# A change to a kernel

A Trainium2 kernel in raw Bass. Each change is traced through the code before it is run; then its result is given, and at the end why.

## The inputs

From the reference program:

~~~python
D_MODEL = 1024
BATCH = 1
SEQ = 512
DEPTH = 2
N_MIXERS = 2
N_MLA = (DEPTH + 1) // 2
N_HGRN = DEPTH // 2
MLA_HEADS = 8
MLA_Q_LORA = 512
MLA_KV_LORA = 256
MLA_NOPE = 128
MLA_ROPE = 64
MLA_V = 128
ROPE_BASE = 10000.0
ATTN_BLOCK = 128
HGRN_HEADS = 8
HGRN_DK = D_MODEL // HGRN_HEADS
HGRN_DV = D_MODEL // HGRN_HEADS
HGRN_CHUNK = 32
D_FF = 4 * D_MODEL
EPS = 1e-6
CHUNK = 64
Q_BLOCK = 128
A_HEADS = 8
A_LAT = 128
IDX_HEADS = 8
IDX_DIM = 64
TOPK_MAX = 256
A_Q_COLS = A_HEADS * A_LAT
A_IN_COLS = A_Q_COLS + A_LAT + IDX_HEADS * IDX_DIM + IDX_DIM + IDX_HEADS
B_HEADS = D_MODEL // 256
B_DK = D_MODEL // B_HEADS
B_DV = 2 * B_DK
B_IN_COLS = 2 * D_MODEL + 2 * (B_HEADS * B_DV)
D_FF_2 = 2816
CONV_W = 3
N_A = (DEPTH + N_MIXERS - 1) // N_MIXERS
N_B = DEPTH // N_MIXERS
_drawn_inputs = setup_inputs
def setup_inputs(seed=0):
    out = dict(first_inputs(seed))
    for name, value in second_inputs(seed + 1).items():
        if name != "x":
            out[name + "_2"] = value
    return out
def setup_inputs(seed=0):
    import zlib
    import numpy as np
    out = dict(_drawn_inputs(seed))
    spreads = {}
    factors = {'hgrn_lb_logits': 7.977,
     'norm_mix_g_2': 3.666,
     'norm_ffn_g_2': 5.184,
     'a_q_g_2': 8.0,
     'a_k_g_2': 8.0,
     'a_iq_g_2': 8.0,
     'a_ik_g_2': 8.0,
     'b_out_g_2': 8.0,
     'f_conv_b_2': 8.0}
    for name, (base, spread) in spreads.items():
        noise = np.random.default_rng([zlib.crc32(name.encode()), seed]).standard_normal(out[name].shape)
        drawn = base * np.exp(spread * noise) if base else spread * noise
        out[name] = __import__('jax').numpy.asarray(drawn.astype(out[name].dtype))
    for name, factor in factors.items():
        out[name] = (out[name] * factor).astype(out[name].dtype)
    return out
~~~

## The kernel

This version passes the check below. Parts that the changes do not touch are left out, as marked.

~~~python
from contextlib import ExitStack
import numpy as np
import concourse.bass as bass
from concourse import mybir
F32 = mybir.dt.float32
F32R = mybir.dt.float32r
I32 = mybir.dt.int32
ALU = mybir.AluOpType
ACT = mybir.ActivationFunctionType
P = 128
T = 512
TB = T // P
D = 1024
DC = D // P
RING = 4
# ... lines 16 to 19 left out
MLA_HEADS, MLA_Q, MLA_KV, MLA_NOPE, MLA_ROPE, MLA_V = 8, 512, 256, 128, 64, 128
# ... lines 21 to 25 left out
DSA_HEADS, DSA_LAT, IDX_HEADS, IDX_DIM = 8, 128, 8, 64
# ... lines 27 to 29 left out
RET_HEADS, RET_DK, RET_DV = 4, 256, 512
# ... lines 31 to 67 left out
class Signal:
    def __init__(self, sem, per=1, credit=0):
        self.sem, self.per, self.credit = sem, per, credit
    def at(self, j, i=0):
        return self.sem, i * self.per + (j + 1 + self.credit)
class Slab:
    def __init__(self, kc, units, parts, across=False):
        self.kc, self.units, self.parts, self.across = kc, units, parts, across
        self.loads = len(parts(0))
class Stage:
    def __init__(self, before, turns, slabs):
        self.turns, self.slabs = turns, slabs
        self.per = sum(s.units for s in slabs)
        assert turns == 1 or (self.per % RING == 0 and len(slabs) % 2 == 0)
        self.base = before.end if before else 0
        self.end = self.base + turns * self.per
        self.slab_base = before.slab_end if before else 0
        self.slab_end = self.slab_base + turns * len(slabs)
        self.loads_base = before.loads_end if before else [0, 0]
        self.loads_per = [0, 0]
        self.first, at = [], 0
        self.loaded_at = []
        for q, s in enumerate(slabs):
            self.first.append(at)
            at += s.units
            self.loads_per[self.slot(q)] += s.loads
            self.loaded_at.append(self.loads_per[self.slot(q)])
        self.loads_end = [b + turns * n for b, n in zip(self.loads_base, self.loads_per)]
        self.before_last = before.slabs[-1].units if before else 0
    def slot(self, q):
        return (self.slab_base + q) % 2
    def bank(self, j):
        return (self.base + j) % RING
# ... lines 101 to 114 left out
def turns(eng, n, body):
# ... lines 116 to 127 left out
def program(nc, x, positions, norm_gains, mla_w_in, mla_q_norm, mla_kv_norm, mla_w_uq, mla_w_ukv, mla_w_o, hgrn_w_in,
# ... lines 129 to 131 left out
    with ExitStack() as ctx:
        def sb(name, width, dt=F32, parts=P):
            return ctx.enter_context(nc.sbuf_tensor(name, [parts, width], dt))
        def sem(name):
            return ctx.enter_context(nc.semaphore(name))
        def signal(name, per=1, credit=0):
            return Signal(sem(name), per, credit)
# ... lines 139 to 141 left out
        def shared(name, per=1, turns=1):
            s, used = shared_sems.get(name) or (sem(name), 0)
            shared_sems[name] = s, used + per * turns
            return Signal(s, per, used)
        def tile(t, c, width=T):
            return t[:, bass.ds(c * width, width)]
# ... lines 148 to 151 left out
        a_hi, a_lo = sb("a_hi", DC * T, F32R), sb("a_lo", DC * T, F32R)
        g_hi, g_lo = sb("g_hi", DC * T, F32R), sb("g_lo", DC * T, F32R)
        acc = sb("acc", DC * T)
        F = sb("F", 20 * T)
# ... lines 156 to 161 left out
        zero, halves, three = tab["small"][:, 3:4], tab["small"][:, 4:6], tab["small"][:, 6:7]
# ... lines 163 to 176 left out
        log_ms, rstd = tile(F, 2), tile(F, 3)
        tmp = [tile(F, 4), tile(F, 5)]
        psum = [ctx.enter_context(nc.psum_tensor(f"proj{b}", [P, T], F32)) for b in range(RING)]
        aux = [ctx.enter_context(nc.psum_tensor(f"aux{b}", [P, T], F32)) for b in range(4)]
# ... lines 181 to 184 left out
        at = 0
# ... lines 186 to 244 left out
        MLA_TURN = 4
# ... lines 246 to 260 left out
        st_mla = [stage(1, turn_slabs(t)) for t in range(0, MLA_HEADS, MLA_TURN)]
# ... lines 262 to 265 left out
        st_mla_o = square_out(mla_w_o[0])
# ... lines 267 to 276 left out
        o1 = DSA_HEADS * DSA_LAT
# ... lines 278 to 311 left out
        this, following, final = (lambda i: i), (lambda i: i + 1), (lambda i: RET_HEADS - 1)
# ... lines 313 to 320 left out
        bank_free = [sem(f"bank_free{b}") for b in range(RING)]
# ... lines 322 to 339 left out
        class Norm:
            squares = groups_done = 0
            def __init__(self, chunks, turns=1, groups=1, matrix=ones, size=None, bank=aux[0]):
                self.chunks, self.per, self.gper = chunks, chunks * groups, groups
                self.matrix, self.bank, self.size = matrix, bank, size or chunks * P
                self.base, self.gbase = Norm.squares, Norm.groups_done
                Norm.squares += turns * self.per
                Norm.groups_done += turns * groups
# ... lines 348 to 369 left out
            def root(self, act, g=0, i=0, users=None, to=rstd):
# ... lines 371 to 374 left out
                act.activation(log_ms, self.bank[:], ACT.Ln, bias=eps, scale=1.0 / self.size).then_inc(log_ready.sem, 1)
# ... lines 376 to 378 left out
                act.activation(to, log_ms, ACT.Exp, scale=-0.5).then_inc(rstd_ready.sem, 1)
            def ready(self, g=0, i=0):
                return rstd_ready.sem, i * self.gper + self.gbase + g + 1
        class AddedNorm(Norm):
            def __init__(self, chunks, total, tiles=None, load=False):
                super().__init__(chunks)
                self.total, self.running, self.tiles, self.load = total, aux[1][:], tiles or sq, load
# ... lines 386 to 422 left out
        class RoundedSum(Norm):
            def __init__(self, turns, size, total, high, low, one):
                super().__init__(RET_DV // P, turns=turns, size=size)
                self.total, self.running = total, aux[1][:]
                self.high, self.low, self.one = high, low, one
                self.high_ready, self.low_ready = shared("sum_high", 1, turns), shared("sum_low", 1, turns)
# ... lines 429 to 457 left out
        class Split:
            def __init__(self, per, turns=1, tiles=tmp):
                self.whole, self.high, self.low = (shared(f"split_{k}", per, turns) for k in ("whole", "hi", "lo"))
                self.tiles = tiles
# ... lines 462 to 471 left out
        def open_unit(pe, st, j, i):
            pe.wait_ge(lo_split, st.done(j, i))
            if st.base + j >= RING:
                pe.wait_ge(bank_free[st.bank(j)], st.uses(j, i))
        def unit_chunk(pe, st, j, k, kc, hi, lo, k0=0, used=None):
            r = st.bank(j)
            w = slice(k * P, k * P + P)
# ... lines 479 to 484 left out
            elif used:
# ... lines 486 to 492 left out
        def units_together(pe, st, js, pre, i):
            for j in js:
                open_unit(pe, st, j, i)
            for k in range(DC):
                w = slice(k * P, k * P + P)
# ... lines 498 to 503 left out
                for j in js:
                    r = st.bank(j)
                    last = pe.matmul(psum[r][:], w_hi[r][:, w], tile(a_lo, k), start=False, stop=k == DC - 1)
# ... lines 507 to 525 left out
        class LateNorm:
            def __init__(self, gain_name, gain_at, total, tiles=None, load=False):
                self.norm = AddedNorm(DC, total, tiles, load)
                self.high, self.low = shared("late_hi", DC), shared("late_lo", DC)
                self.gain = (gain_name, gain_at)
            def column(self, c):
                return gain(self.gain[0], self.gain[1] + c)
            def act(self, act, h_at, to=rstd):
                for c in range(DC):
                    act.wait_ge(*h_at(c))
                    act.activation(tile(a_hi, c), tile(hT, c), ACT.Identity, bias=zero,
                                   scale=self.column(c)).then_inc(self.high.sem, 1)
# ... lines 538 to 543 left out
            def rest(self, dve, c, src=lambda c: tile(hT, c)):
                dve.wait_ge(*self.high.at(c))
                dve.scalar_tensor_tensor(tile(a_lo, c), src(c), self.column(c), tile(a_hi, c).bitcast(F32),
# ... lines 547 to 559 left out
        class PostNorm:
            def __init__(self, gain_at, total, load=False):
                self.norm = LastDirect(DC, total, load=load)
                self.scaled, self.added = shared("post_scaled", DC), shared("post_added", DC)
                self.gain_at = gain_at
                self.rstd, self.scaled_in = aux[0][:], aux[3][:]
            def root(self, act):
                self.norm.root(act, to=self.rstd)
            def dve(self, dve, then=None):
                dve.wait_ge(*self.norm.ready())
                for c in range(DC + 1):
                    if c < DC:
                        if c:
                            dve.wait_ge(*self.added.at(c - 1))
                        dve.scalar_tensor_tensor(self.scaled_in, tile(acc, c), gain("norm", self.gain_at + c), self.rstd,
                                                 ALU.mult, ALU.mult).then_inc(self.scaled.sem, 1)
                        dve.wait_ge(*self.scaled.at(c))
                        dve.tensor_tensor(tile(hT, c), tile(hT, c), self.scaled_in, ALU.add).then_inc(self.added.sem, 1)
# ... lines 578 to 584 stand in the diff
                s = lambda k: shared(f"attn_{k}", n, turns)
                self.scores, self.masked, self.exped, self.inverted, self.normed, self.turned, self.turned_out = (
                    s(k) for k in ("scores", "masked", "exped", "inverted", "normed", "turned", "turned_out"))
                self.biased = s("biased") if row_scale else self.masked
                self.out = shared("attn_out", heads, turns)
                self.out_hi = shared("attn_out_hi", heads, turns)
                self.out_lo = shared("attn_out_lo", heads, turns)
            def s_bank(self, s, i):
                return aux[s % RING] if s % RING < 2 else psum[(self.following[i] + s % RING - 2) % RING]
            def t_bank(self, t, i):
# ... lines 595 to 616 stand in the diff
                        for kb in range(b + 1):
                            last = pe.matmul(self.o_bank(hh, i)[:, b * P:b * P + P], values(hh, kb),
                                             self.pt[t % 2][:, kb * P:kb * P + P], start=kb == 0, stop=kb == b)
                        if b == TB - 1:
                            last.then_inc(self.out.sem, 1)
            def dve(self, dve, i, bias, out_lo, out_hi):
                for s in range(self.n + 6):
                    if s < self.n:
                        w, r = self.keys(s), slice(s % RING, s % RING + 1)
                        dve.wait_ge(*self.scores.at(s, i))
                        plain_wait(dve, s % RING)
                        dve.tensor_tensor_reduce(self.pr[s % RING][:, 0:w], self.s_bank(s, i)[:, 0:w], bias(s), -self.scale,
                                                 -GONE, ALU.add, ALU.min, row_min[:, r]).then_inc(self.masked.sem, 1)
                        if self.row_scale:
                            dve.wait_ge(*self.masked.at(s, i))
                            dve.tensor_scalar(row_bias[:, r], row_min[:, r], self.row_scale(s)[0], None,
                                              ALU.mult).then_inc(self.biased.sem, 1)
                    t = s - 1
                    if 0 <= t < self.n:
                        w, r = self.keys(t), slice(t % RING, t % RING + 1)
                        dve.wait_ge(*self.exped.at(t, i))
                        dve.reciprocal(row_inv[:, r], row_sum[:, r]).then_inc(self.inverted.sem, 1)
# ... lines 639 to 646 stand in the diff
            def act(self, act, i, out_hi):
                for s in range(self.n + 5):
                    t = s - 3
                    if 0 <= t < self.n:
                        w = self.keys(t)
                        act.wait_ge(*self.turned.at(t, i))
                        act.copy(self.pt[t % 2][:, 0:w], self.t_bank(t, i)[:, 0:w]).then_inc(self.turned_out.sem, 1)
                    if s < self.n:
                        w, r = self.keys(s), slice(s % RING, s % RING + 1)
                        act.wait_ge(*self.biased.at(s, i))
                        act.activation(self.pr[s % RING][:, 0:w], self.pr[s % RING][:, 0:w], ACT.Exp,
# ... lines 658 to 665 stand in the diff
            return tab[table][:, (TB - 1 - b) * P:T]
        def turn_block(pe, bank, src):
            for b in range(TB):
                last = pe.transpose(bank[:, b * P:b * P + P], src[:, b * P:b * P + P], ident[:])
            return last
        pre_mla = LateNorm("norm", 0, tile(F, 12), sq + [tmp[0]] + [tile(F, 8 + k) for k in range(4)], load=True)
        x_bank = [aux[0], aux[2], aux[3]]
        x_turn = lambda c: x_bank[c % 3][:]
# ... lines 674 to 692 stand in the diff
                self.l, self.st = l, st_mlp[l]
                self.pre = LateNorm("norm", 32 * l + 16, tile(F, 8), [tile(F, 10 + k) for k in range(DC - 1)])
                self.split = Split(DC, self.st.turns)
                self.factor, self.factor_ready = tile(F, 6), shared("mlp_factor_ready")
                self.post = PostNorm(32 * l + 24, tile(F, 9))
                self.relu = [aux[2][:], aux[3][:]]
                self.square = [aux[0][:], aux[1][:]]
            def pe(self, pe):
                def block(i, first):
                    if first:
                        units_together(pe, self.st, range(3), self.pre, i)
                    for j in range(3 if first else 0, DC):
                        unit(pe, self.st, j, DC, a_hi, a_lo, i)
                        if first and j == 3:
                            self.pre.norm.sum(pe)
                    for m in range(DC):
                        unit(pe, self.st, DC + m, DC, g_hi, g_lo, i,
                             ready=(lambda k: self.split.low.at(k, i)) if m == 0 else None)
                turns_from(pe, self.st.turns, block)
# ... lines 712 to 714 left out
            def act(self, act, h_at):
                self.pre.act(act, h_at)
                act.activation(self.factor, log_ms, ACT.Exp, scale=-1.0).then_inc(self.factor_ready.sem, 1)
                def block(i):
                    for j in range(DC):
                        emptied(act, self.st, j, i)
                        self.split.free(act, j, i)
                        act.activation(self.square[j % 2], self.relu[j % 2],
                                       ACT.Square).then_inc(self.split.whole.sem, 1)
                        act.wait_ge(*self.split.whole.at(j, i))
                        act.copy(tile(g_hi, j), self.square[j % 2]).then_inc(self.split.high.sem, 1)
                turns(act, self.st.turns, block)
                for c in range(DC):
                    emptied(act, self.st, DC + c, self.st.turns - 1)
                    self.post.norm.square(act, tile(acc, c), c)
                self.post.root(act)
            def dve(self, dve, then=None):
                self.pre.adds(dve)
                def block(i, first, last):
                    for j in range(DC + 1):
                        if j < DC:
                            bank = arrived(dve, self.st, j, i)
                            if first:
                                dve.tensor_scalar(self.relu[j % 2], bank[:], 0.0, None,
                                                  ALU.max).then_inc(*taken(self.st, j))
                            else:
                                dve.scalar_tensor_tensor(self.relu[j % 2], bank[:], 0.0, rstd, ALU.max,
                                                         ALU.mult).then_inc(*taken(self.st, j))
                        if j >= 1:
                            dve.wait_ge(*self.split.high.at(j - 1, i))
                            dve.tensor_tensor(tile(g_lo, j - 1), self.square[(j - 1) % 2],
                                              tile(g_hi, j - 1).bitcast(F32), ALU.subtract).then_inc(self.split.low.sem, 1)
                    if first:
                        dve.wait_ge(*self.factor_ready.at(0))
                    for m in range(DC):
                        bank = arrived(dve, self.st, DC + m, i)
                        if first:
                            dve.tensor_tensor(tile(acc, m), bank[:], self.factor, ALU.mult).then_inc(*taken(self.st, DC + m))
                        else:
                            dve.tensor_tensor(tile(acc, m), bank[:], tile(acc, m), ALU.add).then_inc(*taken(self.st, DC + m))
                        if last and m >= 2:
                            self.post.norm.add(dve, m - 1)
                block(0, True, False)
                with dve.Fori(1, self.st.turns - 1) as i:
                    block(i, False, False)
                block(self.st.turns - 1, False, True)
                self.post.dve(dve, then)
        class OutProj:
            def __init__(self, st, hi, lo, post):
                self.st, self.hi, self.lo, self.post = st, hi, lo, post
# ... lines 765 to 784 left out
            def dve(self, dve, then):
                for m in range(1, DC - 1):
                    self.post.norm.add(dve, m)
                emptied(dve, self.st, DC - 1)
                self.post.dve(dve, then)
        out_mla = OutProj(st_mla_o, a_hi, a_lo, post_mla)
# ... lines 791 to 800 left out
        hg_f_ready, hg_k_ready, hg_logf_ready, hg_b_ready, hg_d_ready, hg_d2_ready = (
            signal(f"hg_{n}_ready") for n in ("f", "k", "logf", "b", "d", "d2"))
        hg_e_ready = signal("hg_e_ready", 4)
        hg_q_ready, hg_sig_ready, hg_gate_ready = (signal(f"hg_{n}_ready") for n in ("q", "sig", "gate"))
        hg_rel_ready, hg_dec_ready = signal("hg_rel_ready", 2), signal("hg_dec_ready", 2)
        hg_cleared = signal("hg_cleared")
        hg_scores, hg_masked = signal("hg_scores"), signal("hg_masked")
        hg_v_turned, hg_v_ready, hg_k_turned, hg_kT_ready = (
            signal(f"hg_{n}") for n in ("v_turned", "v_ready", "k_turned", "kT_ready"))
        hg_u, hg_state_ready = signal("hg_u"), signal("hg_state_ready", HG_N - 1)
        hg_o = signal("hg_o")
        hg_squares, hg_log, hg_rstd = r_square, r_log, r_col
        hg_ytok = tmp[1]
        hg_summed, hg_logged, hg_rooted, hg_scaled, hg_y_turned = (
            signal(f"hg_{n}") for n in ("summed", "logged", "rooted", "scaled", "y_turned"))
        first_halves, half_high = signal("first_halves"), signal("half_high")
# ... lines 817 to 834 left out
        idx_ready, key_gained, key_ready = signal("idx_ready", 2), signal("key_gained"), signal("key_ready")
        c_turned, c_ready = signal("c_turned"), signal("c_ready")
        wi_ready, wi_scaled = signal("wi_ready"), signal("wi_scaled")
        r_sums, r_ready, r_factors = (signal(n) for n in ("r_sums", "r_ready", "r_factors"))
        rel_ready, rel_taken, rel_scaled, rel_first, rel_added = (
            signal(n) for n in ("rel_ready", "rel_taken", "rel_scaled", "rel_first", "rel_added"))
        dsa_bias_ready = signal("dsa_bias_ready")
        DSA_TURN = 4
        DSA_COLS = DSA_TURN * TB
        n_dq = Norm(DSA_TURN, groups=DSA_HEADS // DSA_TURN, size=DSA_LAT, bank=aux[2])
        q_ln_ready, q_rough_ready = (signal(f"q_{n}_ready", DSA_HEADS // DSA_TURN) for n in ("ln", "rough"))
        q_step = signal("q_step", 5)
# ... lines 847 to 853 left out
        class Ffn:
            def __init__(self, l):
                self.l = l
                self.pre = LateNorm("ffn", DC * l, tile(F, 14), load=l == 1)
                self.u = [[tile(F, 6 + 2 * s + r) for r in range(2)] for s in range(2)]
                self.x = [[aux[2 * s + r][:] for r in range(2)] for s in range(2)]
                self.parts = []
                for k, (st, first, size) in enumerate(st_ffn[l]):
                    self.parts.append((st, first, size, Split(size, st.turns), shared("ffn_tap2", 2 * size, st.turns),
                                       shared("ffn_tap1", 2 * size, st.turns), shared("ffn_tap0", 2 * size, st.turns),
                                       shared("ffn_silu", size, st.turns)))
                self.last = st_ffn[l][-1]
# ... lines 866 to 868 left out
            def pe(self, pe):
                for st, first, size, split, *_ in self.parts:
                    def block(i, start):
                        start = start and first == 0
                        if start:
                            unit(pe, st, 0, DC, a_hi, a_lo, i, ready=self.pre.low.at)
                            unit(pe, st, 1, DC, a_hi, a_lo, i)
                            self.pre.norm.sum(pe)
                        for j in range(2 if start else 0, 2 * size):
                            unit(pe, st, j, DC, a_hi, a_lo, i)
                        unit_pair(pe, st, 2 * size, size, g_hi, g_lo, i, lambda c: split.low.at(c, i))
                        for m in range(2, DC):
                            unit(pe, st, 2 * size + m, size, g_hi, g_lo, i)
                    turns_from(pe, st.turns, block)
            def act(self, act, h_at):
                self.pre.act(act, h_at)
                l = self.l
                for st, first, size, split, tap2, tap1, tap0, silu in self.parts:
                    def block(i):
                        for j in range(size):
                            for s in range(2):
                                c = i * DC + first + j + s * FF2C
                                u = self.u[s][j % 2]
                                emptied(act, st, 2 * j + s, i)
                                act.activation(u, self.x[s][j % 2], ACT.Identity, bias=conv_col(l, 3, c),
                                               scale=conv_col(l, 2, c)).then_inc(tap2.sem, 1)
                                if s == 0:
                                    act.wait_ge(*tap0.at(2 * j, i))
                                    act.activation(self.x[0][j % 2], u, ACT.Silu).then_inc(silu.sem, 1)
                            act.wait_ge(*split.whole.at(j, i))
                            act.copy(tile(g_hi, j), self.x[1][j % 2]).then_inc(split.high.sem, 1)
                    turns(act, st.turns, block)
            def dve(self, dve, then=None):
                dve.wait_ge(*self.pre.norm.ready())
                l = self.l
                for st, first, size, split, tap2, tap1, tap0, silu in self.parts:
                    def block(i):
# ... lines 906 to 909 left out
                        for j in range(size):
                            for s in range(2):
                                u, x, n = self.u[s][j % 2], self.x[s][j % 2], 2 * j + s
                                bank = arrived(dve, st, n, i)
                                dve.tensor_tensor(x, bank[:], rstd, ALU.mult).then_inc(*taken(st, n))
# ... lines 915 to 962 left out
        block = ctx.enter_context(nc.Block())
# ... lines 964 to 995 left out
        def _(pool):
# ... lines 997 to 1007 left out
            def key_scaled():
                pool.wait_ge(*key_gained.at(0))
                pool.wait_ge(*n_key.ready())
                pool.tensor_tensor(dsa_kT, dsa_kT, rstd, ALU.mult).then_inc(key_ready.sem, 1)
# ... lines 1012 to 1031 left out
            for st in stages:
                def split(i):
                    for q, s in enumerate(st.slabs):
                        pool.wait_ge(loaded[st.slot(q)], st.loaded(q, i))
                        v = raw_view(st.slot(q), s)
                        for m in range(s.units):
# ... lines 1038 to 1042 left out
                            elif st.base + j >= RING:
                                pool.wait_ge(unit_done, st.done(j - RING, i))
# ... lines 1045 to 1053 left out
                            if n:
                                first = pool.tensor_scalar(hi[:, 0:n], src[:, 0:n], 1.0, 0.0, ALU.mult, ALU.add)
                            if halves_apart:
                                first.then_inc(half_high.sem, 1)
                                pool.wait_ge(*half_high.at(0))
                                pool.tensor_tensor(lo[:, 0:n], src[:, 0:n], hi[:, 0:n].bitcast(F32), ALU.subtract)
                                pool.wait_ge(unit_done, st.done(j - RING, i))
# ... lines 1061 to 1076 left out
        def _(act):
# ... lines 1078 to 1129 left out
            def hg_gates(i):
# ... lines 1131 to 1137 left out
                act.activation(hg_e[1], hg_d, ACT.Exp, scale=-1.0).then_inc(hg_e_ready.sem, 1)
# ... lines 1139 to 1146 left out
            def hg_normed(i):
# ... lines 1148 to 1153 left out
                act.activation(hg_log[:], hg_squares[:], ACT.Ln, bias=eps, scale=1.0 / P).then_inc(hg_logged.sem, 1)
                act.wait_ge(*hg_logged.at(0, i))
                act.activation(hg_rstd[:], hg_log[:], ACT.Exp, scale=-0.5).then_inc(hg_rooted.sem, 1)
# ... lines 1157 to 1180 left out
            def iq_root(n, h0, h1):
                act.wait_ge(sq_used.sem, n.base + n.chunks)
                act.activation(by_head(iq_log[:], h0, h1), by_head(iq_cols, h0, h1), ACT.Ln, bias=eps,
                               scale=1.0 / IDX_DIM).then_inc(log_ready.sem, 1)
                act.wait_ge(log_ready.sem, n.gbase + 1)
                act.activation(by_head(iq_rstd[:], h0, h1), by_head(iq_log[:], h0, h1), ACT.Exp,
                               scale=-0.5).then_inc(rstd_ready.sem, 1)
# ... lines 1188 to 1195 left out
            def rel_scale(r):
# ... lines 1197 to 1201 left out
                act.activation(idx_rel[r % 4][:, 0:w], idx_rel[r % 4][:, 0:w], ACT.Identity, bias=zero,
                               scale=wi_tok[:, c:c + 1]).then_inc(rel_scaled.sem, 1)
            for g in range(3):
                emptied(act, st_dsa, IQ_UNIT[g])
                n_iq.square(act, idx_q[g], g)
                if g == 1:
                    act.wait_ge(*r_sums.at(0))
                    act.activation(r_log[:], r_cols, ACT.Ln, bias=eps, scale=1.0 / D).then_inc(r_ready.sem, 1)
# ... lines 1210 to 1220 left out
            act.activation(r_square[:], r_log[:], ACT.Exp, scale=-1.0).then_inc(r_ready.sem, 1)
            act.activation(r_col[:], r_log[:], ACT.Exp, scale=-0.5).then_inc(r_ready.sem, 1)
            act.wait_ge(*r_ready.at(2))
            act.activation(r_square[:], r_square[:], ACT.Identity, bias=zero, scale=1.0 / DSA_LAT).then_inc(r_factors.sem, 1)
            act.activation(r_col[:], r_col[:], ACT.Identity, bias=zero, scale=0.5).then_inc(r_factors.sem, 1)
            emptied(act, st_dsa, C_UNIT)
            n_key.square(act, dsa_cT, 0)
            act.activation(dsa_kT, dsa_cT, ACT.Identity, bias=zero, scale=qk_gain[:]).then_inc(key_gained.sem, 1)
            act_block = lambda t, g, b: t[:, g * DSA_COLS:(g + 1) * DSA_COLS].rearrange("p (c b) -> p c b", b=TB)[:, :, b:b + 1]
            def q_root(g):
# ... lines 1231 to 1233 left out
                for b in range(TB):
                    last = act.activation(act_block(q_ms[:], g, b), act_block(aux[2], g, b), ACT.Identity, bias=eps,
                                          scale=r_square[:, b:b + 1])
# ... lines 1237 to 1240 left out
                act.activation(q_rough[:, s], q_log[:, s], ACT.Exp, scale=-0.5).then_inc(q_rough_ready.sem, 1)
# ... lines 1242 to 1268 left out
            for g in range(DSA_HEADS // DSA_TURN):
                at_dsa[g].act(act, 0, lambda hh, g=g: tile(g_hi, g * DSA_TURN + hh))
            ffn[0].act(act, lambda c: (bank_free[st_dsa_o.bank(c)], st_dsa_o.uses(c) + 1))
            pre_ret.act(act, ffn[0].h_at)
            def ret_head(st, i, h, last):
                early = 2 if last else RV
                for b in range(ret_wide):
                    act.wait_ge(*ret_v_done.at(b, h))
                    act.activation(ret_v_hi[b], psum[st.bank(b)][:], ACT.Identity, bias=zero,
                                   scale=ret_cols[:, b:b + 1]).then_inc(ret_v_high.sem, 1)
# ... lines 1279 to 1306 left out
        @block.vector
        def _(dve):
# ... lines 1309 to 1334 left out
            def take_c(c):
                unit_of = c if c < 4 else KV_UNIT + c - 4
                bank = arrived(dve, st_mla_in, unit_of)
                dve.tensor_tensor(mla_c[c], bank[:], mla_factor, ALU.mult).then_inc(*taken(st_mla_in, unit_of))
# ... lines 1339 to 1365 left out
            step(dve.tensor_scalar(iqk_halves[:], halves, iqk_gain[:], None, ALU.mult))
            def normed_c(n, gain_name, first, count_c):
                dve.wait_ge(*n.ready())
                for c in range(count_c + 1):
                    if c < count_c:
                        s_c.free(dve, first + c)
                        dve.scalar_tensor_tensor(s_c.tiles[(first + c) % 2], mla_c[first + c], gain(gain_name, c), mla_rstd,
                                                 ALU.mult, ALU.mult).then_inc(s_c.whole.sem, 1)
                    if c >= 1:
                        k = first + c - 1
                        s_c.rest(dve, tile(g_lo, k), tile(g_hi, k), k)
            def rotate(st, j, dst, done):
                bank = arrived(dve, st, j)
                dve.tensor_tensor(tmp[0], bank[:], rope_cos, ALU.mult)
                for r in range(0, P, MLA_ROPE // 2):
                    here = slice(r, r + MLA_ROPE // 2)
                    other = r ^ (MLA_ROPE // 2)
                    last = dve.tensor_tensor(tmp[1][here, :], bank[other:other + MLA_ROPE // 2, :], rope_sin[here, :], ALU.mult)
                last.then_inc(*taken(st, j))
                emptied(dve, st, j)
                dve.tensor_tensor(dst, tmp[0], tmp[1], ALU.add).then_inc(done.sem, 1)
            dve.wait_ge(*sin_ready.at(1))
# ... lines 1388 to 1395 stand in the diff
            normed_c(n_ckv, "mla_kv", 4, 2)
            dve.wait_ge(tables_in, TABLES_IN)
            dve.wait_ge(*s_c.low.at(5))
            def mla_heads(st, i):
# ... lines 1400 to 1406 stand in the diff
            out_mla.dve(dve, mlp[0].pre)
            mlp[0].dve(dve, pre_hg)
            pre_hg.adds(dve)
            dve.memset(hg_a, 0.0).then_inc(hg_cleared.sem, 1)
            dve.wait_ge(*hg_cleared.at(0))
            dve.wait_ge(*pre_hg.norm.ready())
            by_chunk = lambda t: t.rearrange("p (n c) -> p n c", n=HG_N)
# ... lines 1414 to 1491 left out
            for r in range(2):
                there = slice(r * IDX_DIM, (r + 1) * IDX_DIM)
# ... lines 1494 to 1498 left out
            for r in (1, 0):
                dve.scalar_tensor_tensor(idx_keys[r], idx_k, iqk_halves[:, r:r + 1], rstd, ALU.mult,
# ... lines 1501 to 1505 left out
            for h in range(IDX_HEADS):
# ... lines 1507 to 1510 left out
                dve.scalar_tensor_tensor(dsa_bias[1][:, 0:2 * P], idx_rel[h % 4][:, 0:2 * P], wi_tok[:, c:c + 1],
                                         dsa_bias[1][:, 0:2 * P] if h else causal("admissible", 1), ALU.mult,
# ... lines 1513 to 1515 left out
            for b in range(1, TB):
                w = (b + 1) * P
                score = dsa_bias[b][:, 0:w]
                dve.wait_ge(*(rel_added.at((b - 1) * IDX_HEADS - 1) if b > 1 else rel_first.at(IDX_HEADS - 1)))
                rounds = TOPK // 8
                for n in range(rounds):
                    dve.max(top8[:], score)
                    dve.drain()
                    dve.match_replace(score, top8[:], score, GONE)
                    dve.drain()
                dve.tensor_scalar(score, score, GONE / 2, NEG, ALU.is_gt, ALU.mult).then_inc(dsa_bias_ready.sem, 1)
            dve.wait_ge(*dsa_bias_ready.at(TB - 2))
            for g in range(DSA_HEADS // DSA_TURN):
                dve.wait_ge(*n_dq.ready(g))
                at_dsa[g].dve(dve, 0, lambda t: dsa_bias[t % TB][:, 0:(t % TB + 1) * P] if t % TB else causal("admissible", 0),
                              lambda hh, g=g: tile(g_lo, g * DSA_TURN + hh), lambda hh, g=g: tile(g_hi, g * DSA_TURN + hh))
# ... lines 1532 to 1540 left out
            for table in (ret_cos, ret_sin):
                dve.tensor_tensor(table[:], table[:], rstd, ALU.mult).then_inc(ret_factors.sem, 1)
            dve.tensor_copy(ret_factor[:], rstd).then_inc(ret_factors.sem, 1)
# ... lines 1544 to 1561 left out
            def ret_head(st, i, h, last):
# ... lines 1563 to 1605 left out
                def scaled(m):
                    dve.scalar_tensor_tensor(ret_raw[m], ret_raw[m], gain("ret_out", h * RV + m), rstd, ALU.mult,
# ... lines 1608 to 1657 left out
        @block.tensor
        def _(pe):
# ... lines 1660 to 1669 left out
            unit(pe, st_mla_in, 0, DC, a_hi, a_lo, ready=pre_mla.low.at)
            unit(pe, st_mla_in, 1, DC, a_hi, a_lo)
# ... lines 1672 to 1675 left out
            unit(pe, st_mla_in, 2, DC, a_hi, a_lo)
            unit(pe, st_mla_in, 3, DC, a_hi, a_lo)
            n_cq.sum(pe, 0)
            n_cq.sum(pe, 1)
            unit(pe, st_mla_in, KR_UNIT, DC, a_hi, a_lo)
            n_cq.sum(pe, 2)
            n_cq.sum(pe, 3)
            unit(pe, st_mla_in, KV_UNIT, DC, a_hi, a_lo)
            unit(pe, st_mla_in, KV_UNIT + 1, DC, a_hi, a_lo)
            n_ckv.sum(pe, 0)
            def mla_heads(st, i):
                def values():
                    pe.wait_ge(lo_split, st.done(VALUES))
                    r, kc = st.bank(VALUES), MLA_KV // P
                    for b in range(TB):
                        for k in range(kc):
                            w = slice(k * T, (k + 1) * T)
# ... lines 1693 to 1697 left out
                for j in range(st.per):
                    if i and j == RING - 1:
                        pe.wait_ge(*at_mla.out_lo.at(MLA_TURN - 1, i - 1))
                    if j == VALUES:
                        values()
                    elif j not in KEYS:
                        unit(pe, st, j, MLA_Q // P, g_hi, g_lo, ready=s_c.low.at if j == 0 else None)
                        if i == 0 and j == 0:
                            n_ckv.sum(pe, 1)
                    else:
# ... lines 1708 to 1722 stand in the diff
            pe.wait_ge(tables_in, TABLES_IN)
            out_mla.pe(pe, lambda k: at_mla.out_lo.at(k))
            mlp[0].pe(pe)
            def hg_units(js, i):
                for j in js:
                    unit(pe, st_hg, j, DC, a_hi, a_lo, i)
            def hg_inside(i):
                pe.wait_ge(*hg_rel_ready.at(1, i))
                for g in range(TB):
                    s = slice(g * P, g * P + P)
# ... lines 1733 to 1739 left out
            def hg_outer(i):
# ... lines 1741 to 1743 left out
                def outer(g):
                    for c in range(HG_G):
                        t = slice(c * HG_CHUNK, (c + 1) * HG_CHUNK)
                        s = slice(g * P, g * P + P)
# ... lines 1748 to 1753 left out
            def hg_output(i):
                pe.wait_ge(*hg_state_ready.at(HG_N - 2, i))
                for g in range(TB):
                    s = slice(g * P, g * P + P)
                    pe.matmul(aux[0][:, s], hg_a[:, s], hg_v[:, s], start=g == 0, stop=True, skip_group_check=True)
                for n in range(1, HG_N):
                    g, c = n // HG_G, n % HG_G
                    there = slice(c * HG_CHUNK, (c + 1) * HG_CHUNK)
                    t = slice(n * HG_CHUNK, (n + 1) * HG_CHUNK)
# ... lines 1763 to 1769 left out
            pre_hg.sum_in_unit(pe, st_hg, 3, a_hi, a_lo)
            hg_units((0, 1), 1)
            open_unit(pe, st_hg, 2, 1)
            for k in range(DC // 2):
                unit_chunk(pe, st_hg, 2, k, DC, a_hi, a_lo)
            hg_inside(0)
            hg_keys(0)
            for k in range(DC // 2, DC):
                unit_chunk(pe, st_hg, 2, k, DC, a_hi, a_lo)
# ... lines 1779 to 1782 left out
            def hg_head(i):
# ... lines 1784 to 1786 left out
                for k in range(DC):
                    if k == DC // 2 - 1:
                        hg_turn(i - 1)
                    unit_chunk(pe, st_hg, 1, k, DC, a_hi, a_lo)
# ... lines 1791 to 1824 left out
            pre_dsa.sum_in_unit(pe, st_dsa, IK_UNIT, a_hi, a_lo)
# ... lines 1826 to 1840 left out
            for k in range(DC):
                if k == 2:
# ... lines 1843 to 1847 left out
                    for c in range(3):
                        n_iq.sum_tokens(pe, c, lambda b, c=c: 64 + b * IDX_HEADS + 2 * c, halves)
                if k == 5:
                    n_ik.sum(pe, 0)
                unit_chunk(pe, st_dsa, IQ_UNIT[3], k, DC, a_hi, a_lo)
            open_unit(pe, st_dsa, C_UNIT, 0)
            for k in range(DC):
                unit_chunk(pe, st_dsa, C_UNIT, k, DC, a_hi, a_lo)
                if k == 2:
                    emptied(pe, st_dsa, IQ_UNIT[3])
                    pe.wait_ge(*wi_ready.at(0))
                    n_iq_last.sum_tokens(pe, 0, lambda b: 64 + b * IDX_HEADS + 6, halves)
# ... lines 1860 to 1865 left out
            for k in range(DC):
                unit_chunk(pe, st_dsa, Q0, k, DC, a_hi, a_lo)
# ... lines 1868 to 1872 left out
            for k in range(DC):
# ... lines 1874 to 1876 left out
                unit_chunk(pe, st_dsa, Q0 + 1, k, DC, a_hi, a_lo)
# ... lines 1878 to 1890 left out
            def dsa_score(g, t, o, w):
# ... lines 1892 to 1896 left out
                hh, b = g * DSA_TURN + t // TB, t % TB
# ... lines 1898 to 1914 left out
            def ret_head(st, i, h, last):
# ... lines 1916 to 1931 left out
                def scores(b):
# ... lines 1933 to 2013 left out
        return nc.dram_tensor(name, a.shape, mybir.dt.from_np(a.dtype), kind="ExternalInput").ap()
# ... lines 2015 to 2022 left out
~~~

## The check

Each version is built for the chip and then run in the instruction-level simulator with its race detector on. The run must end, and the outputs must be finite and agree with the reference within bounds. A version can fail by a data race, a semaphore race, a deadlock, NaN or inf, wrong values, a read of memory that it has not written, or a refusal by the build. The simulator fills memory that was never written with NaN and refuses most reads of bytes that still belong to an earlier tile.

## Change 1, to the kernel above

~~~diff
--- before.py
+++ after.py
@@ -578,7 +578,8 @@
                     if c >= 1 and then:
                         then.rest(dve, c - 1)
         class Attention:
-            def __init__(self, heads, turns, scale, pr, pt, following, row_scale=None, chained=False):
+            def __init__(self, heads, turns, scale, pr, pt, following, row_scale=None, chained=False, paired=False):
+                self.paired = paired
                 self.heads, self.scale, self.pr, self.pt, self.row_scale = heads, scale, pr, pt, row_scale
                 self.following, self.chained = following, chained
                 self.n = n = heads * TB
@@ -595,22 +596,30 @@
                 return psum[(self.following[i] + 2) % RING] if t % 2 else aux[2]
             def o_bank(self, hh, i):
                 return psum[(self.following[i] + 3) % RING] if hh % 2 else aux[3]
+            def head(self, t):
+                return t // (2 * TB) * 2 + t % 2 if self.paired else t // TB
+            def block(self, t):
+                return t % (2 * TB) // 2 if self.paired else t % TB
             def keys(self, t):
-                return (t % TB + 1) * P
+                return (self.block(t) + 1) * P
             def pe(self, pe, i, score, values):
                 for s in range(self.n + 4):
-                    if s < self.n:
+                    if s < self.n and not self.paired:
                         score(s, self.s_bank(s, i), self.keys(s)).then_inc(self.scores.sem, 1)
                     t = s - 3
                     if 0 <= t < self.n:
                         pe.wait_ge(*self.normed.at(t, i))
-                        for kb in range(t % TB + 1):
+                        for kb in range(self.block(t) + 1):
                             k = slice(kb * P, kb * P + P)
                             last = pe.transpose(self.t_bank(t, i)[:, k], self.pr[t % RING][:, k], ident[:])
                         last.then_inc(self.turned.sem, 1)
+                    if s < self.n and self.paired and s % 2 == 0:
+                        first, second = score(s, self.s_bank(s, i), self.s_bank(s + 1, i), self.keys(s))
+                        first.then_inc(self.scores.sem, 1)
+                        second.then_inc(self.scores.sem, 1)
                     t = s - 4
                     if t >= 0:
-                        hh, b = t // TB, t % TB
+                        hh, b = self.head(t), self.block(t)
                         if b == 0 and (hh >= 2 or self.chained):
                             pe.wait_ge(*self.out_lo.at(hh - 2, i))
                         pe.wait_ge(*self.turned_out.at(t, i))
@@ -639,8 +648,9 @@
                         dve.wait_ge(*self.inverted.at(t, i))
                         dve.tensor_scalar(self.pr[t % RING][:, 0:w], self.pr[t % RING][:, 0:w], row_inv[:, r], None,
                                           ALU.mult).then_inc(self.normed.sem, 1)
-                    hh = (s - 6) // TB
-                    if s >= 6 and s - 6 == hh * TB + TB - 1:
+                    t = s - (5 if self.paired else 6)
+                    if 0 <= t < self.n and self.block(t) == TB - 1:
+                        hh = self.head(t)
                         dve.wait_ge(*self.out_hi.at(hh, i))
                         dve.tensor_tensor(out_lo(hh), self.o_bank(hh, i)[:], out_hi(hh).bitcast(F32),
                                           ALU.subtract).then_inc(self.out_lo.sem, 1)
@@ -658,8 +668,9 @@
                                        bias=(row_bias if self.row_scale else row_min)[:, r],
                                        scale=self.row_scale(s)[1] if self.row_scale else -1.0,
                                        accum_out=row_sum[:, r]).then_inc(self.exped.sem, 1)
-                    hh = (s - 5) // TB
-                    if s >= 5 and s - 5 == hh * TB + TB - 1:
+                    t = s - 5
+                    if 0 <= t < self.n and self.block(t) == TB - 1:
+                        hh = self.head(t)
                         act.wait_ge(*self.out.at(hh, i))
                         act.copy(out_hi(hh), self.o_bank(hh, i)[:]).then_inc(self.out_hi.sem, 1)
         def causal(table, b):
@@ -674,19 +685,18 @@
         mla_factor, mla_rstd = tile(acc, 6), aux[1][:]
         mla_c = [tile(F, 6 + c) for c in range(6)]
         k_rope, rope_cos, rope_sin = tile(F, 12), tile(F, 13), tile(F, 14)
-        k_rope_odd = rstd
         pos_i, pos_f, angle, cycles, reduced = (tile(F, 15 + k) for k in range(5))
         reduced_cos = pos_f
         n_cq, n_ckv = Norm(MLA_Q // P), Norm(MLA_KV // P)
         s_c = Split(6, tiles=[aux[2][:], aux[3][:]])
         angle_ready, sin_ready = signal("angle_ready"), signal("sin_ready")
-        k_rope_turned, k_rope_ready = signal("k_rope_turned"), signal("k_rope_ready", 2)
+        k_rope_turned, k_rope_ready = signal("k_rope_turned"), signal("k_rope_ready")
         qn, q_rope, kn = [tile(F, 6 + k) for k in range(4)], [tile(F, 10), tile(F, 11)], [tile(F, 15 + k) for k in range(4)]
         vtok = [tile(acc, k) for k in range(TB)]
         q_rope_ready = signal("q_rope_ready", 2)
         mla_v_done = signal("mla_v_done", TB - 1)
         at_mla = Attention(MLA_TURN, MLA_HEADS // MLA_TURN, MLA_SCALE, [tile(acc, 4 + k) for k in range(3)] + [log_ms], sq,
-                           [st_mla[1].bank(0), st_mla_o.bank(0)])
+                           [st_mla[1].bank(0), st_mla_o.bank(0)], paired=True)
         post_mla = PostNorm(8, tile(F, 6))
         class Mlp:
             def __init__(self, l):
@@ -1388,8 +1398,7 @@
             step(dve.tensor_scalar(rope_sin, rope_sin, rope_sign, None, ALU.mult))
             rotate(st_mla_in, KR_UNIT, k_rope, k_rope_turned)
             dve.wait_ge(*k_rope_turned.at(0))
-            dve.scalar_tensor_tensor(k_rope_odd, k_rope, halves[:, 1:2], mla_factor, ALU.mult, ALU.mult).then_inc(k_rope_ready.sem, 1)
-            dve.scalar_tensor_tensor(k_rope, k_rope, halves[:, 0:1], mla_factor, ALU.mult, ALU.mult).then_inc(k_rope_ready.sem, 1)
+            dve.tensor_tensor(k_rope, k_rope, mla_factor, ALU.mult).then_inc(k_rope_ready.sem, 1)
             take_c(4)
             normed_c(n_cq, "mla_q", 0, 4)
             take_c(5)
@@ -1400,7 +1409,7 @@
                 rotate(st, 2, q_rope[0], q_rope_ready)
                 dve.wait_ge(*q_rope_ready.at(0, i))
                 rotate(st, PAIR + 2, q_rope[1], q_rope_ready)
-                at_mla.dve(dve, i, lambda t: causal("causal", t % TB), lambda hh: tile(a_lo, i * MLA_TURN + hh),
+                at_mla.dve(dve, i, lambda t: causal("causal", at_mla.block(t)), lambda hh: tile(a_lo, i * MLA_TURN + hh),
                            lambda hh: tile(a_hi, i * MLA_TURN + hh))
             for t, st in enumerate(st_mla):
                 mla_heads(st, t)
@@ -1708,15 +1717,19 @@
                         unit(pe, st, j, MLA_KV // P, g_hi, g_lo, k0=MLA_Q // P,
                              ready=(lambda k: s_c.low.at(4 + k)) if j == KEYS[0] else None)
                 pe.wait_ge(*q_rope_ready.at(1, i))
-                pe.wait_ge(*k_rope_ready.at(1))
+                pe.wait_ge(*k_rope_ready.at(0))
                 emptied(pe, st, st.per - 2)
-                def score(t, o, w):
-                    hh, b = t // TB, t % TB
+                def score(t, o0, o1, w):
+                    hh, b = at_mla.head(t), at_mla.block(t)
+                    q = slice(b * P, b * P + P)
+                    even, odd = slice(0, MLA_ROPE), slice(MLA_ROPE, 2 * MLA_ROPE)
                     if t == 2:
                         emptied(pe, st, st.per - 1)
-                    pe.matmul(o[:, 0:w], qn[hh][:, b * P:b * P + P], kn[hh][:, 0:w], start=True, stop=False)
-                    return pe.matmul(o[:, 0:w], q_rope[hh // 2][:, b * P:b * P + P],
-                                     (k_rope_odd if hh % 2 else k_rope)[:, 0:w], start=False, stop=True)
+                    pe.matmul(o0[:, 0:w], qn[hh][:, q], kn[hh][:, 0:w], start=True, stop=False)
+                    pe.matmul(o1[:, 0:w], qn[hh + 1][:, q], kn[hh + 1][:, 0:w], start=True, stop=False)
+                    first = pe.matmul(o0[:, 0:w], q_rope[hh // 2][even, q], k_rope[even, 0:w], start=False, stop=True)
+                    second = pe.matmul(o1[:, 0:w], q_rope[hh // 2][odd, q], k_rope[odd, 0:w], start=False, stop=True)
+                    return first, second
                 at_mla.pe(pe, i, score, lambda hh, kb: vtok[kb][:, hh * P:hh * P + P])
             for t, st in enumerate(st_mla):
                 mla_heads(st, t)
~~~

### Trace

1. The hunks in order.
 - `Attention.__init__`: gains `paired=False`.
 - `head`, `block`, `keys`: new step-to-(head, block) map.
 - `Attention.pe`: paired scores are issued two at a time, after the transposes. Touches `aux[0..1]`, `psum[f..f+1]` (f = `following[i]`) and semaphore `scores`.
 - `Attention.dve`: `out_lo` at lag 5 when paired; touches `o_bank`, `out_hi`, `out_lo`.
 - `Attention.act`: the `out_hi` trigger goes through `block`/`head`.
 - Setup: `k_rope_odd` (in `rstd`) goes, `k_rope_ready` has one increment per round, `at_mla` is paired.
 - DVE rope: two masked products become one `tensor_tensor` in place on F tile 12.
 - DVE `mla_heads`: the causal slice is chosen by `at_mla.block(t)`.
 - PE `score`: four matmuls for two heads, the rope ones over 64 partitions each.

2. Map, with TB = 4 and n = 16. `t // (2 * TB) * 2 + t % 2` and `t % (2 * TB) // 2` give t=0 (0,0), t=1 (1,0), t=2 (0,1), t=6 (0,3), t=7 (1,3), t=8 (2,0), t=9 (3,0), t=14 (2,3), t=15 (3,3). All 16 pairs appear once. Heads finish in order 0, 1, 2, 3, so `out.at(hh)`, `out_hi.at(hh)` and `out_lo.at(hh)` still count correctly. For even t the two steps share a block, hence one width `keys(s)`. Unpaired, the formulas reduce to `t // TB` and `t % TB`, and the DVE trigger to the old s − 6, so `at_dsa` is unchanged.

3. Can the early second score overwrite a bank still being read? At PE trip s (even), `score` writes the banks of s and s+1, last used by s−4 and s−3. Before it in the same trip stands `pe.wait_ge(*self.normed.at(t, i))` with t = s−3. DVE's `normed(s-3)` follows `exped(s-3)`, which follows `masked(s-3)`, whose increment sits on the instruction reading that bank. Trip 4: `normed(1)` covers banks 0 and 1 for scores 4 and 5. The moved transposes close this.

4. Is `pr[s % RING]` free when DVE writes it? DVE waits `scores.at(s)`. The last reader of the slot is transpose s−4. Scores 4 and 5 are issued in trip 4 after transpose 1, with transpose 0 in trip 3. The Trainium skill's tensor-engine page says MATMULs start and complete in program order, so `scores(5)` implies transpose 1 is done. Closed for every even pair.

5. `first.then_inc` is on the third matmul, `second.then_inc` on the fourth. Value s+1 therefore means `o0` is complete, and s+2 means `o1`. DVE may read `o0` while PE writes `o1`; these are different banks (`aux[0]`/`aux[1]`, or `psum[f]`/`psum[f+1]`), so there is no collision.

6. Deadlock through the values? Trip 12 of PE: transpose 9 needs `normed(9)` (DVE trip 10); scores 12 and 13 go out; then values(8), head 2 block 0, waits `out_lo.at(0)`.
 - DVE produces that at s=11 (t=6), after masked(11) and normed(10), waiting `out_hi(0)`.
 - ACT gives `out_hi(0)` at s=11, after turned(8) (PE trip 11), masked(11) and `out(0)` (values(6), PE trip 10).
 - masked(11) needs scores(11), issued in PE trip 10.
 No link reaches PE trip 12, so this is acyclic.

7. Next, values(9) in PE trip 13 waits `out_lo(1)`, made at DVE s=12. That needs scores(12), issued in PE trip 12 ahead of values(8), and `out_hi(1)`. ACT s=12 needs turned(9) (first in PE trip 12), masked(12) and `out(1)` (values(7), trip 11). Acyclic too.

8. Start and tail. Trip 0 issues scores 0 and 1, trip 2 scores 2 and 3; transpose 0 is in trip 3. DVE trip 1 needs scores(1), available; normed(0) follows. At the end, PE trips 18 and 19 compute values 14 and 15; ACT copies at s=19 and 20 (range ends at 20); DVE subtracts at s=19 and 20 (range ends at 21). Every head is emitted.

9. Transposed banks and `pt`. Transpose t is at trip t+3, after trip t+2 waited `turned_out(t-2)`. ACT writes `pt[t % 2]` after turned(t), which follows values(t−2) of trip t+2. These distances are as before. The `o_bank`s alternate between `aux[3]` and `psum[f+3]`; each block's group runs start to stop uninterrupted, and a later `start` clears bits, not the earlier columns' data.

10. Across turns: unit j=3 of turn 1 waits `out_lo.at(3, 0)`. Its increment follows heads 0 to 2 on DVE, so `psum[f+3]` and `aux[3]` are read out before reuse. `psum[f+2]` is released by PE's own wait on `turned_out(15)`, and the score banks by `normed(15)`.

11. Does head 1 have its operands at t=0? Previously `qn[1]` and `kn[1]` were first read at t=4, after the t=2 wait `emptied(pe, st, st.per - 1)`. Now `emptied(pe, st, st.per - 2)` and the `q_rope` and `k_rope` waits precede, but not the t=2 wait. The printed DVE `mla_heads` takes only units 2 and PAIR+2, so the other units leave through another engine; the ACT lines are left out. `rotate(st, PAIR + 2, q_rope[1], q_rope_ready)` shows units grouped by head pair, so head 1's precede pair 1's, and the last unit is not expected to be head 1's. An in-order evacuation makes the `per - 2` wait cover `kn[1]`. The unit order itself is not printed, so some doubt remains. The t==2 test still fires, since t takes even values.

12. Rope arithmetic. Formerly odd heads used `k_rope` times `halves[:, 1:2]`, even heads times `halves[:, 0:1]`, over all 128 rows. `halves` also serves as the per-head summing matrix, which fits 0/1 masks. Dropping zero rows leaves rows 0–63 for even and 64–127 for odd heads: the same sum. The old odd product needed real key data in rows 64–127, so both halves are filled by `rotate`.

13. Ordering of `k_rope`: DVE waits `k_rope_turned.at(0)`, multiplies in place with exact overlap, and increments once. PE now waits `k_rope_ready.at(0)`, value 1, in both turns. The count matches. `mla_factor` was already read at this point by the removed lines. `rstd` loses a user and no printed line reads `k_rope_odd`.

14. Are the 64-row matmuls legal? Both operands start at partition 0, or both at 64, and 64 is an allowed row start. The skill's PSUM page warns that different row tiles must not write one bank at once. Row tile 0 writes `o0` and row tile 64 writes `o1`, different banks. Each accumulates after a full-array matmul with `start=True` in its own bank, and no other start hits that bank in between. Outputs start at partition 0 with M = 128 and at most 512 columns.

15. The bias slice: `causal("causal", at_mla.block(t))` has width (b+1)·128, equal to `keys(t)`. For t=7 both are 512.

16. Weighing: no certain fault. The riskiest new access is the early read of head 1's `qn`/`kn` at t=0, rested on the `per - 2` wait and pair grouping; the reuse of score banks by s+1 closes on `normed.at(s-3)`. The forecast is a pass, with a race from step 11 as the main alternative.

Verdict before the run: it passes the check (chance of passing: 84 in 100).

### Result

The version passed the check. It also gave the right result on a Trainium2 chip.

## Why change 1 passed

A near version failed with a data race:

~~~text
RaceCondition: Single-core race (core 0)
WRITE(acc) without proper synchronization with prior op READ(acc) which is PE instruction #348, but this WRITE is only synchronized with PE instructions through #347.
Prior Instruction I-9071 :  PE Matmult wait:S[attn_normed]>=2 out=[dt.float32@proj0_set:[[512, 128], [1, 128]]] in=[dt.float32@ident_set:[[128, 128], [1, 128]], dt.float32@acc_set+2560:[[4096, 128], [1, 128]]] start_tensor_calc=True stop_tensor_calc=True is_transpose=True tile_size=(128, 128) tile_position=(0, 0)  update:S[attn_turned]++1
[cut]
~~~

From that version to this one:

~~~diff
--- before.py
+++ after.py
@@ -605,12 +605,5 @@
             def pe(self, pe, i, score, values):
                 for s in range(self.n + 4):
-                    if s < self.n and self.paired:
-                        if s % 2 == 0:
-                            if s >= RING:
-                                pe.wait_ge(*self.normed.at(s + 1 - RING, i))
-                            first, second = score(s, self.s_bank(s, i), self.s_bank(s + 1, i), self.keys(s))
-                            first.then_inc(self.scores.sem, 1)
-                            second.then_inc(self.scores.sem, 1)
-                    elif s < self.n:
+                    if s < self.n and not self.paired:
                         score(s, self.s_bank(s, i), self.keys(s)).then_inc(self.scores.sem, 1)
                     t = s - 3
@@ -621,4 +614,8 @@
                             last = pe.transpose(self.t_bank(t, i)[:, k], self.pr[t % RING][:, k], ident[:])
                         last.then_inc(self.turned.sem, 1)
+                    if s < self.n and self.paired and s % 2 == 0:
+                        first, second = score(s, self.s_bank(s, i), self.s_bank(s + 1, i), self.keys(s))
+                        first.then_inc(self.scores.sem, 1)
+                        second.then_inc(self.scores.sem, 1)
                     t = s - 4
                     if t >= 0:
~~~

The weakest place is the reuse of a `pr[s % RING]` slot. With `paired=True`, one even trip issues the scores of s and s+1, and DVE overwrites each slot with `tensor_tensor_reduce` after waiting on that step's own `self.scores` value (the body of `plain_wait`, which follows it, is left out). So `scores` for s+1 must also imply that transpose s−3, the last reader of that slot, is finished.

In this version the paired `score` call stands after the transposes in the trip. At s = 4, transpose 1 is issued before scores 4 and 5. The Trainium skill's tensor-engine page says MATMULs start and complete in program order, so `scores` for 5 proves transpose 1 done.

The near version issued the pair before the transposes, guarded by `pe.wait_ge(*self.normed.at(s + 1 - RING, i))`. That wait protects the score bank, which DVE has read by then, but not `pr`. The message shows it: a PE transpose reading `acc` after `wait:S[attn_normed]>=2`, that is transpose 1, as PE instruction #348, while the write to `acc` is ordered only through #347. The write is likely the masked reduce of s = 5 into `pr[1]`; the message prints only the read. The deciding rule comes from the code's wait chain, and the message confirms it.

The trace in hindsight. The forecast was right. Step 4 decided it: "Scores 4 and 5 are issued in trip 4 after transpose 1" is exactly the order that the near version lacked. Step 3 credits the moved transposes for the bank; there `normed.at(s-3)` is what closes it, and the near version kept an equal wait, since s + 1 − RING is s − 3. Step 16 ranks the `qn`/`kn` read riskiest and names bank reuse, while the tight place was `pr`. Step 11 rested on left-out ACT lines and an unprinted unit order; the pass settles that doubt for the simulator's race check, and the chip run gave the right result. Step 12's reading of `halves` as 0/1 masks was inferred from use; the passing values bear it out.

To carry over. When scores are issued a pair at a time, check that the later step's completion still follows the transpose that last read its `pr` slot; a wait that frees the PSUM bank does not free that slot.
